# A change to a kernel

A Trainium2 kernel in raw Bass. Each change is traced through the code before it is run; then its result is given, and at the end why.

## The inputs

From the reference program:

~~~python
D_MODEL = 1024
BATCH = 1
SEQ = 128
DEPTH = 2
DEC_BATCH = 1
DEC_SEQ = 128
PAST_LEN = 128
GRID_W = 64
N_EVEN = (DEPTH + 1) // 2
N_ODD = DEPTH // 2
POOL_WINDOWS = (2, 4, 8, 16)
POOL_GROUPS = 4
POOL_GROUP_DIM = D_MODEL // 8
POOL_DIM = POOL_GROUPS * POOL_GROUP_DIM
HEAD_DIM = 64
N_Q_HEADS = (D_MODEL // 2) // HEAD_DIM
N_KV_HEADS = 2
Q_PER_KV = N_Q_HEADS // N_KV_HEADS
Q_DIM = N_Q_HEADS * HEAD_DIM
KV_DIM = N_KV_HEADS * HEAD_DIM
ATTN_WINDOW = 128
ATTN_BLOCK = 128
ATTN_SCALE = HEAD_DIM ** -0.5
ROPE_BASE = 10000.0
ROPE_AXIS_DIM = HEAD_DIM // 2
IN_AB = POOL_DIM + Q_DIM + 2 * KV_DIM
MIX_AB = POOL_DIM + Q_DIM
CONV_DIM = D_MODEL
CONV_WIDTH = 31
N_GROUPS = 4
EXPERTS_PER_GROUP = 4
N_EXPERTS = N_GROUPS * EXPERTS_PER_GROUP
TOP_K_IN_GROUP = 2
EXPERT_HIDDEN = D_MODEL // 2
EPS = 1e-6
NEG_BIG = -1e30
kernel_name = "hybrid_pool_swa_conformer_hmoe_dit_step"
~~~

The reference program's inputs, by name, type and shape:

~~~text
x_prompt: float32 [1, 128, 1024]
x_sample: float32 [1, 128, 1024]
cache_k: float32 [1, 1, 128, 2, 64]
cache_v: float32 [1, 1, 128, 2, 64]
c: float32 [1, 1024]
c_ctx: float32 [1024]
w_ada: float32 [2, 1024, 6144]
b_ada: float32 [2, 6144]
norm_mix_g: float32 [2, 1024]
norm_ffn_g: float32 [2, 1024]
w_in_ab: float32 [1, 1024, 1280]
pool_w: float32 [1, 4, 128, 128]
pool_scale: float32 [1, 512]
attn_sink: float32 [1, 8]
w_out_ab: float32 [1, 1024, 1024]
conv_w1: float32 [1, 1024, 2048]
conv_b1: float32 [1, 2048]
conv_dw: float32 [1, 31, 1024]
conv_dw_b: float32 [1, 1024]
conv_ln_g: float32 [1, 1024]
conv_ln_b: float32 [1, 1024]
conv_w2: float32 [1, 1024, 1024]
conv_b2: float32 [1, 1024]
router_grp: float32 [2, 1024, 4]
router_exp: float32 [2, 4, 1024, 4]
moe_w1: float32 [2, 16, 1024, 512]
moe_w3: float32 [2, 16, 1024, 512]
moe_w2: float32 [2, 16, 512, 1024]
final_g: float32 [1024]
~~~

## The kernel

This version passes the check below. Parts that the changes do not touch are left out, as marked.

~~~python
from contextlib import ExitStack
# ... lines 2 to 7 stand in the diff
F32 = mybir.dt.float32
AX = mybir.AxisListType
D = 1024
DC = D // P
TG = 128
NT = 2 * TG
HD = 64
NH = 8
NE = 16
FF = 512
FC = FF // P
# ... lines 19 to 27 left out
TAP_CHUNKS = 4
QUAD = 4
QUADS = (TAPS + 1) // QUAD
# ... lines 31 to 33 left out
def last_taps():
    done, count = [0] * TAP_CHUNKS, 0
    for n in range(2 * TAPS + STAGGER):
        if n < 2 * TAPS:
            count += 1
            done[2 * (n // TAPS)] = count
        if n >= STAGGER:
            count += 1
            done[2 * ((n - STAGGER) // TAPS) + 1] = count
    return done
# ... lines 44 to 55 stand in the diff
def ada_keys(l, *parts):
    return [("ada", l, 2 * p + h) for p in parts for h in range(2)]
# ... lines 58 to 77 left out
def place_tiles():
    slots = []
    for n, key in enumerate(STREAM):
# ... lines 81 to 88 left out
        else:
            slots.append(SLOTS - back % (SLOTS + 1))
    turns = [slots[:n + 1].count(s) for n, s in enumerate(slots)]
    before = [max((m for m in range(n) if slots[m] == s), default=None) for n, s in enumerate(slots)]
    before[slots.index(SPARE)] = TILE["out", 0, 0]
    return slots, turns, before
SLOT, TURN, BEFORE = place_tiles()
# ... lines 96 to 102 stand in the diff
        def sem(name):
            return ctx.enter_context(nc.semaphore(name))
        ps = ctx.enter_context(nc.psum_tensor("ps", [P, 8, 512], F32))
        psx = ps[:, 0:4, :].rearrange("p b (h t) -> p (b h) t", h=2)
# ... lines 107 to 113 left out
        cst = sb("cst", [P, C_W])
        ones = sb("ones", [P, P])
        xtok = sb("xtok", [P, 2, D])
        xT = sb("xT", [P, DC, NT])
        hT = sb("hT", [P, DC, NT])
        sq = sb("sq", [P, DC, NT])
# ... lines 120 to 156 left out
        work = sb("work", [P, 6144])
# ... lines 158 to 168 left out
        ushift = [flat[:, a:a + quad].rearrange("p (b g t) -> p b g t", b=4, g=2)
                  for flat, a in ((work, at), (work, at + quad), (tail, 0), (heads, 0))]
        conv = work[:, at + 2 * quad:at + 2 * quad + DC * NT].rearrange("p (c t) -> p c t", c=DC)
        block_taps = QUADS * P // QUAD
        qtap = [[flat[:, a + b * block_taps:a + (b + 1) * block_taps].rearrange("p (s q) -> p s q", s=QUADS)
                 for b in range(blocks)] for flat, a, blocks in (
                     (stage, 0, 4), (stage, 4 * block_taps, 4), (tail, quad, 3))]
# ... lines 176 to 182 stand in the diff
        hid = work[:, 18 * P:22 * P]
        hidT = work[:, 22 * P:26 * P].rearrange("p (f j) -> p f j", f=FC)
        ysel = work[:, 26 * P:34 * P]
        hperm = work[:, 6 * P:22 * P].rearrange("p (k t) -> p k t", k=DC)
# ... lines 187 to 192 stand in the diff
        lg = sb("lg", [P, 2, 20])
# ... lines 194 to 200 stand in the diff
        rest = sb("rest", [P, 2, 2])
        over = sb("over", [P, PAIRS])
        path = sb("path", [P, PAIRS], mybir.dt.int32)
        ident = cst[:, C_ID:C_ID + P]
        rot = cst[:, C_ROT:C_ROT + P]
        cos = cst[:, C_COS:C_COS + P]
        sin = cst[:, C_SIN:C_SIN + P]
# ... lines 208 to 213 stand in the diff
        slot_full = [sem(f"slot_full{s}") for s in range(SLOTS + 1)]
        tiles_used = sem("tiles_used")
# ... lines 216 to 228 left out
        s_xt = sem("s_xt")
# ... lines 230 to 242 left out
        ss_done = sem("ss_done")
# ... lines 244 to 283 left out
        y_zeroed = sem("y_zeroed")
        mask_ready = sem("mask_ready")
# ... lines 286 to 292 stand in the diff
        hsel_lo = [sem(f"hsel_lo_{r}") for r in ("round0", "round1", "again")]
# ... lines 294 to 300 left out
        ysel_done = [sem(f"ysel_done_round{r}") for r in range(2)]
        ysel_lo = [sem(f"ysel_lo_round{r}") for r in range(2)]
        ysel_hi = [sem(f"ysel_hi_round{r}") for r in range(2)]
        round_done = [sem(f"round_done{r}") for r in range(2)]
        pick_back = sem("pick_back")
# ... lines 306 to 311 left out
        dense_sil_ready = sem("dense_sil_ready")
# ... lines 313 to 319 stand in the diff
        s_out = sem("s_out")
# ... lines 321 to 328 left out
        def used(eng, key):
            eng.wait_ge(tiles_used, TILE[key] + 1)
        def product(eng, done, kind, l, k):
            if k % 4 < 2:
                eng.wait_ge(done, k // 4 + 1)
# ... lines 334 to 346 left out
        def _(sp):
            def load(key):
# ... lines 349 to 351 left out
                dst = place(n)[:, 0:DC * width].rearrange("p (k n) -> p k n", k=DC)
                if BEFORE[n] is not None:
                    sp.wait_ge(tiles_used, BEFORE[n] + 1)
                sp.dma_start(dst, src.rearrange("(k p) n -> p k n", p=P)).then_inc(slot_full[SLOT[n]], 16)
            for g, x in enumerate((x_prompt, x_sample)):
                sp.dma_start(xtok[:, g, :], x[0]).then_inc(s_x, 16)
# ... lines 358 to 360 left out
            def load_experts(l):
                first = TILE["w1", l, 0]
                def expert_tile(i, t, expert):
                    n = first + SLOTS * i + t
                    dst = place(n).rearrange("p (k n) -> p k n", k=FC if t >= 4 else DC)
                    src = (moe_w1, moe_w3, moe_w2)[t // 2][l, expert].rearrange("(p k) n -> p k n", p=P)
                    sp.dma_start(dst, src).then_inc(slot_full[SLOT[n]], 16)
                for i in range(PAIRS):
                    for t in range(SLOTS):
                        sp.wait_ge(tiles_used, BEFORE[first + SLOTS * i + t] + 1)
# ... lines 371 to 375 left out
            for g, y in enumerate((y_prompt, y_sample)):
                sp.wait_ge(out_ready[g], 2)
                sp.dma_start(y[0], xtok[:, g, :]).then_inc(s_out, 16)
            sp.wait_ge(s_out, 64)
        @block.tensor
        def _(pe):
            def mm(out, lhsT, rhs, start=True, stop=True):
                return nc.tensor.matmul(out, lhsT, rhs, start=start, stop=stop, skip_group_check=True)
            def ada_rows(keys, j):
# ... lines 385 to 392 left out
                last.then_inc(tiles_used, 1)
# ... lines 394 to 403 left out
            def column_sums(dst, src, ready, count, done):
# ... lines 405 to 407 left out
                last.then_inc(done, 1)
            def norm_sum(n, k):
                pe.wait_ge(sq_ready, DC * n + k + 1)
                last = mm(ps_norm, ones[:, :], sq[:, k, :], k == 0, k == DC - 1)
                if k == DC - 1:
                    last.then_inc(ss_done, 1)
# ... lines 414 to 450 left out
            def project(key, out, ready=None):
# ... lines 452 to 458 left out
                last.then_inc(tiles_used, 1)
# ... lines 460 to 470 left out
            last.then_inc(tiles_used, 1)
            pe.wait_ge(s_kv, 48)
            nc.tensor.transpose(ps[:, 4, NT + P:NT + 2 * P], cktok[:, :], ident).then_inc(qkv_done, 1)
# ... lines 474 to 476 left out
            mm(ps[:, 4, 0:P], rot, kT[:, 0, TG:NT]).then_inc(rot_done, 1)
# ... lines 478 to 526 left out
            for n in range(2):
# ... lines 528 to 539 left out
                last.then_inc(tiles_used, 1)
# ... lines 541 to 545 left out
            def gather(which, half):
                for k in range(4 * half, 4 * half + 4):
                    for g in range(2):
# ... lines 549 to 558 stand in the diff
                    if j == 0:
                        pe.wait_ge(hsel_lo[r], n + 1)
                        pe.wait_ge(mod_taken, (6, 9)[l])
                    else:
                        pe.wait_ge(spread_ready[r], n + 1)
# ... lines 564 to 572 stand in the diff
                            last = mm(ps[c, bank, :], hsel[:, k, c], w[u][:, k, :], k == 0, k == DC - 1)
                        if k == 0 and j == 2 and r == 0:
                            pe.wait_ge(hid_done[r], n * 2 + 1)
                            pe.sem_inc(tiles_used, 2)
# ... lines 577 to 582 stand in the diff
                        pe.wait_ge(hid_done[r], n * 2 + 2)
                        pe.sem_inc(tiles_used, 2)
                    if f % 2 == 0:
                        pe.wait_ge(hid_ready[r], n * 2 + (f // 2 + 1))
                    last = nc.tensor.transpose(ps[:, 6 + f // 2, (f % 2) * P:(f % 2 + 1) * P],
                                               hid[:, f * P:(f + 1) * P], ident)
# ... lines 589 to 595 stand in the diff
                    if ahead:
                        pe.wait_ge((hsel_lo, hsel_hi)[h][0], n + 2)
                    for f in range(FC):
                        if h == 0 and f % 2 == 0:
                            pe.wait_ge((hidT_lo[r], hidT_hi[r])[f // 2], n + 1)
                        for u in range(2):
# ... lines 602 to 617 stand in the diff
                w1, w3, w2 = experts_of(l, i)
                pe.wait_ge(mod_taken, (6, 9)[l])
                pe.wait_ge(y_zeroed, l + 1)
# ... lines 621 to 627 left out
                mm(ps[:, 4, :], ones[:, :], gate_diag).then_inc(gatebc_done, 1)
                pe.wait_ge(gatebc_ready, n + 1)
                for u in range(2):
# ... lines 631 to 640 left out
                    for f in range(FC):
                        pe.wait_ge(dense_act_ready, n * 2 * FC + (FC * u + f + 1))
                        for m in range(DC):
                            last = mm(psx[:, m, :], w2[u][:, f, m * P:(m + 1) * P], dense_act[:, f, :],
                                      False, True)
                last.then_inc(round_done[1], 1)
# ... lines 647 to 652 stand in the diff
                        gather(1, 0)
# ... lines 654 to 658 left out
                    with pe.Else():
                        beyond(l, i)
                        pe.sem_inc(spread_done[1], 1)
                        pe.sem_inc(gather_done[1], 2)
                        pe.sem_inc(turn_done[1], 2)
                        pe.sem_inc(ysel_done[1], 2)
                        pe.sem_inc(hid_done[1], 2)
                    pe.wait_ge(round_done[1], n + 1)
                    pe.wait_ge(pick_back, n + 1)
# ... lines 668 to 672 left out
            def moe(l, n):
# ... lines 674 to 694 left out
                mm(ps_rank[:, 2, :], ones[:, :], mask[:, 1, :], False, True).then_inc(rank_done, 1)
                pe.wait_ge(htok_ready, 4 * l + 4)
                pe.wait_ge(slot_ready, l + 1)
                pe.wait_ge(picked[0], l * (PAIRS + 1) + 1)
                gather(0, 0)
                gather(0, 1)
                for i in range(PAIRS):
# ... lines 702 to 706 left out
                    pe.sem_inc(spread_done[1], 1)
# ... lines 708 to 710 left out
                    pe.sem_inc(ysel_done[1], 2)
                    pe.sem_inc(hid_done[1], 2)
                    pe.sem_inc(round_done[1], 1)
# ... lines 714 to 721 left out
            for h in range(2):
# ... lines 723 to 737 left out
                pe.sem_inc(tiles_used, 2)
# ... lines 739 to 802 left out
        def _(act):
# ... lines 804 to 827 left out
            def squares(n, start, stop):
                for k in range(start, stop):
                    act.wait_ge(x_ready, DC * n + k + 1)
                    nc.scalar.activation(sq[:, k, :], xT[:, k, :], ACT.Square).then_inc(sq_ready, 1)
            def norm_act(n, shift, meanwhile=None, start=0):
# ... lines 833 to 835 left out
                act.wait_ge(ss_done, n + 1)
                nc.scalar.activation(root[:, :], ps_norm, ACT.Sqrt, bias=eps[:, 0:1],
                                     scale=1.0 / D).then_inc(root_ready, 1)
# ... lines 839 to 850 left out
            def take_part(keys):
# ... lines 852 to 855 left out
                nc.scalar.activation(part[:, n % 2, :], ps_part, ACT.Copy).then_inc(part_ready, 1)
# ... lines 857 to 863 left out
            nc.scalar.activation(apad[:, :, :, APAD:APAD + TG],
                                 psx[:, 0:4, :].rearrange("p c (g t) -> p c g t", g=2), ACT.Copy).then_inc(a_ready, 1)
            act.wait_ge(qkv_done, 1)
            nc.scalar.activation(kvctx[:, :], ps[:, 5, 0:2 * P], ACT.Copy).then_inc(kv_ready, 1)
            act.wait_ge(kv_ready, 1)
            act.dma_start(state_k[0, 0].rearrange("t h d -> t (h d)"), kvctx[:, 0:P]).then_inc(s_out, 16)
            act.dma_start(state_v[0, 0].rearrange("t h d -> t (h d)"), kvctx[:, P:2 * P]).then_inc(s_out, 16)
# ... lines 871 to 886 left out
            for b in (1, 3, 5):
                act.wait_ge(pt_done, b + 1)
                nc.scalar.activation(probsT[:, 4 * b:4 * b + 4, :], ps[:, b, :], ACT.Copy).then_inc(pt_ready, 1)
            act.wait_ge(pv_done, 1)
            nc.scalar.activation(mixT[:, 4:8, :], psx[:, 0:4, :], ACT.Copy).then_inc(mix_ready, 1)
            norm_act(1, (0, 24))
            take_part(ADA_ROOT[0])
            def take_low(which, count):
                act.wait_ge(gather_done[which], 2 * count + 1)
                nc.scalar.activation(hsel[:, 0:4, :], ps[:, 4, :].rearrange("p (k j) -> p k j", k=4),
                                     ACT.Copy).then_inc(hsel_lo[which], 1)
            def compact(l, i, r):
                n = i + l * PAIRS
                act.wait_ge(hid_done[r], n * 2 + 1)
                nc.scalar.activation(sil, ps[:, 6, :], ACT.Silu).then_inc(sil_ready[r], 1)
                if r == 0 and i + 1 < PAIRS:
                    take_low(0, n + 1)
# ... lines 904 to 911 stand in the diff
                for b in range(4):
                    last = nc.scalar.activation(hperm[:, 2 * b:2 * b + 2, :],
                                                ps[:, 4 + b, :].rearrange("p (k t) -> p k t", k=2), ACT.Copy)
# ... lines 915 to 922 left out
            def crowded(l, i):
                n = i + l * PAIRS
                with nc.body(f"act_crowded_{n}", parent=act_at[n], valid_engines=[mybir.EngineType.Activation]):
# ... lines 926 to 931 left out
                    with act.Else():
# ... lines 933 to 936 left out
                        act.sem_inc(ysel_lo[1], 1)
                    act.wait_ge(round_done[1], n + 1)
# ... lines 939 to 944 stand in the diff
                    nc.scalar.activation(htok[:, b // 2, :].rearrange("t (k p) -> t k p", k=DC)[:, :, rows],
                                         ps[:, b, :].rearrange("t (p k) -> t k p", k=DC),
                                         ACT.Copy).then_inc(htok_ready, 1)
# ... lines 948 to 950 left out
                last.then_inc(y_zeroed, 1)
                act.wait_ge(gexp_in, l + 1)
                nc.scalar.activation(rs[:, 2:4, :], rs[:, 0:2, :], ACT.Exp).then_inc(gexp_out, 1)
                nc.scalar.activation(rg[:, 1], rg[:, 0], ACT.Exp).then_inc(gexp_out, 1)
                act.wait_ge(slot_ready, l + 1)
                take_low(0, l * PAIRS)
                for i in range(PAIRS):
# ... lines 958 to 966 left out
                    act.sem_inc(ysel_lo[1], 1)
# ... lines 968 to 1001 left out
            nc.scalar.activation(mean[:, :], ps[:, 0, 0:NT], ACT.Copy, scale=1.0 / D).then_inc(mean_ready, 1)
            load_sqrt()
            for k in range(DC):
                act.wait_ge(cent_ready, k + 1)
                nc.scalar.activation(sq[:, k, :], conv[:, k, :], ACT.Square).then_inc(csq_ready, 1)
            act.wait_ge(var_done, 1)
            nc.scalar.activation(root[:, :], ps[:, 1, 0:NT], ACT.Sqrt, bias=eps[:, 0:1],
                                 scale=1.0 / D).then_inc(croot_ready, 1)
            for k in range(DC):
                act.wait_ge(cn_ready, k + 1)
                nc.scalar.activation(hT[:, k, :], conv[:, k, :], ACT.Silu, bias=vec[:, V_LNB + k:V_LNB + k + 1],
                                     scale=vec[:, V_LNG + k:V_LNG + k + 1]).then_inc(cs_ready, 1)
# ... lines 1014 to 1027 left out
            for b in range(3):
                act.wait_ge(out_t, b + 1)
                nc.scalar.activation(xtok[:, b // 2, (b % 2) * 512:(b % 2 + 1) * 512], ps[:, b, :],
                                     ACT.Copy).then_inc(out_ready[b // 2], 1)
# ... lines 1032 to 1038 left out
        def _(pool):
# ... lines 1040 to 1050 left out
            pool.dma_start(rows_dw[:, :], conv_dw[0, :, 0:D // 2]).then_inc(s_rows_dw, 16)
            whole = QUAD * (QUADS - 1)
            for j in range(QUAD):
                s = QUADS if j < TAPS - whole else QUADS - 1
                pool.dma_start(rows_q[0:s, :, j, :],
                               conv_dw[0, j:j + QUAD * (s - 1) + 1:QUAD, D // 2:D].rearrange(
                                   "s (n c) -> s n c", c=P // QUAD)).then_inc(s_rows_dw, 16)
# ... lines 1058 to 1060 left out
            pool.sem_inc(small_issued, 1)
# ... lines 1062 to 1068 stand in the diff
            src, at = apad, 0
            for n in range(4):
                step = 1 << n
                length = AL - 2 * step + 1
                dst = asum[:, n % 2]
                nc.gpsimd.tensor_tensor(dst[:, n:4, :, 0:length], src[:, n:4, :, 0:length],
                                        src[:, n:4, :, step:step + length], ALU.add).then_inc(s_pool, 1)
                pool.wait_ge(s_pool, 3 * n + 1)
                lo = APAD - WINDOWS[n] // 2
                nc.gpsimd.tensor_tensor(mean4[:, :, :], dst[:, n, :, lo:lo + TG],
                                        icnt[:, n:n + 1, :].to_broadcast([P, 2, TG]), ALU.mult).then_inc(s_pool, 1)
                pool.wait_ge(s_pool, 3 * n + 2)
                last = nc.gpsimd.tensor_tensor(apad[:, n, :, APAD:APAD + TG], mean4[:, :, :],
                                               apad[:, n, :, APAD:APAD + TG], ALU.subtract).then_inc(s_pool, 1)
# ... lines 1083 to 1094 stand in the diff
            V = nc.vector
            def link(ins):
                chain[0] += 1
                ins.then_inc(s_dve, 1)
                dve.wait_ge(s_dve, chain[0])
# ... lines 1100 to 1132 left out
            for k in range(DC):
                dve.wait_ge(s_xt, k // 2 + 1)
                V.tensor_copy(xT[:, k, :], psx[:, k, :]).then_inc(x_ready, 1)
# ... lines 1136 to 1156 left out
            V.tensor_copy(qT, psx[:, 4:8, :]).then_inc(qraw_ready, 1)
# ... lines 1158 to 1171 left out
            V.tensor_tensor(qT[:, :, TG:NT], rt[:, 0:4, :], rt2[:, 0:4, :], ALU.add).then_inc(qk_ready, 1)
# ... lines 1173 to 1182 left out
            V.tensor_scalar(nmax[:, :, :], nmax[:, :, :], -1.0, None, ALU.mult).then_inc(nmax_ready, 1)
            dve.wait_ge(nmax_ready, 1)
            V.tensor_tensor(esink[:, :, :], nmax[:, :, :], sink[:, :].unsqueeze(1).to_broadcast([P, 2, NH]),
                            ALU.add).then_inc(nmax_ready, 1)
# ... lines 1187 to 1213 left out
            def wide(v, n=4):
                return v.unsqueeze(2).to_broadcast([P, 2, n])
            def route(l):
# ... lines 1217 to 1224 left out
                sel = rg[:, 3].unsqueeze(3).to_broadcast([P, 2, 4, 4])
# ... lines 1226 to 1237 left out
                V.tensor_tensor(mask[:, :, :].rearrange("p g (a e) -> p g a e", a=4), sel,
                                rg[:, 11].unsqueeze(2).to_broadcast([P, 2, 4, 4]), ALU.mult).then_inc(mask_ready, 1)
# ... lines 1240 to 1242 left out
                link(V.scalar_tensor_tensor(out=slot[:, :, 0:NE], in0=ps_rank[:, 0:2, :], scalar=1.0,
                                            in1=mask[:, :, :], op0=ALU.add, op1=ALU.mult))
                V.tensor_scalar(slot[:, :, 0:NE], slot[:, :, 0:NE], -1.0, None, ALU.add)
                link(V.tensor_reduce(crowd[:, :], ps_rank[:, 2, :].rearrange("p (i u) -> p i u", u=2), AX.X, ALU.max))
                link(V.tensor_scalar(over[:, :], crowd[:, :], LIMITS[1], None, ALU.is_gt))
# ... lines 1248 to 1254 stand in the diff
                link(V.tensor_tensor(t0, t0, gsum, ALU.mult))
                link(V.reciprocal(t0, t0))
                link(V.tensor_tensor(rs[:, 9], rs[:, 2], t0, ALU.mult))
                link(V.tensor_tensor(rs[:, 10], rs[:, 3], t0, ALU.mult))
# ... lines 1259 to 1299 stand in the diff
                    f = slice(2 * h, 2 * h + 2)
                    V.tensor_tensor(hid[:, h * 2 * P:(h + 1) * 2 * P].rearrange("s (f p) -> s f p", f=2),
# ... lines 1302 to 1314 stand in the diff
                                                   scalar=CAP - 0.5, in1=gate[:, :, 2 * i:2 * i + 2],
                                                   op0=ALU.is_gt, op1=ALU.mult)
                link_rest.then_inc(rest_ready, 1)
                dve.wait_ge(rest_ready, n + 1)
                shape = [P, 2, 2, TG]
                V.tensor_tensor(gate_diag.rearrange("p (u g) t -> p u g t", u=2),
                                ident.unsqueeze(1).unsqueeze(1).to_broadcast(shape),
                                rest[:, :, :].rearrange("p g u -> p u g").unsqueeze(
                                    3).to_broadcast(shape), ALU.mult).then_inc(gdiag_ready, 1)
# ... lines 1324 to 1327 left out
                for u in range(2):
                    for m in range(FC):
                        turn = FC * u + m + 1
                        dve.wait_ge(dense_sil_ready, n * 2 * FC + turn)
                        V.tensor_tensor(dense_sil[:, m, :], dense_sil[:, m, :], gatebc[:, u, :],
                                        ALU.mult).then_inc(gated, 1)
                        dve.wait_ge(gated, n * 2 * FC + turn)
                        V.tensor_tensor(dense_act[:, m, :], dense_sil[:, m, :], ps[:, 4 + m, NT:2 * NT],
                                        ALU.mult).then_inc(dense_act_ready, 1)
            def crowded(l, i):
                n = i + l * PAIRS
# ... lines 1339 to 1346 stand in the diff
                        dve.sem_inc(gdiag_ready, 1)
                        dve.sem_inc(gatebc_ready, 1)
                        dve.sem_inc(dense_act_ready, 2 * FC)
                        dve.sem_inc(gated, 2 * FC)
# ... lines 1351 to 1359 stand in the diff
                        dve.sem_inc(hidT_hi[1], 1)
                        dve.sem_inc(ysel_hi[1], 1)
                    dve.wait_ge(round_done[1], n + 1)
                    take_high(2, n)
                    dve.br(f"dve_round_{n}")
            def experts(l):
# ... lines 1366 to 1371 left out
                take_high(0, l * PAIRS)
                for i in range(PAIRS):
                    n = i + l * PAIRS
                    way = dve.value_load(path[0:1, i:i + 1], min_val=0, max_val=2)
                    dve_at[n] = nc.cur_bb
# ... lines 1377 to 1385 stand in the diff
                    dve.sem_inc(hid_ready[1], 2)
                    dve.sem_inc(hidT_hi[1], 1)
                    dve.sem_inc(ysel_hi[1], 1)
# ... lines 1389 to 1393 left out
                    dve.br(f"dve_round_{n}")
# ... lines 1395 to 1401 stand in the diff
            norm_dve(2, lambda k, g: gain[:, 1, 0, k, g:g + 1])
            V.memset(upad[:, :, :, 0:HALF], 0.0)
            link(V.memset(upad[:, :, :, HALF + TG:UL], 0.0))
            def quad_taps(j, a, b):
                shape = [P, QUADS, P // QUAD]
# ... lines 1407 to 1413 left out
            def glu(m):
                dve.wait_ge(sig_ready, m + 1)
                gates = sq[:, m, :].rearrange("p (g t) -> p g t", g=2)
                V.scalar_tensor_tensor(out=upad[:, m, :, HALF:HALF + TG] if m < TAP_CHUNKS else gates,
                                       in0=ps[:, m % 6, 0:NT].rearrange("p (g t) -> p g t", g=2),
                                       scalar=vec[:, V_CB1 + m:V_CB1 + m + 1], in1=gates,
                                       op0=ALU.add, op1=ALU.mult).then_inc(u_ready, 1)
            count = [0]
            upto = [0] * TAP_CHUNKS
            def tap(k, t):
                if t == 0:
                    dve.wait_ge(u_ready, k + 1)
                    V.tensor_scalar(cv[k], upad[:, k, :, 0:TG], dw[:, k, 0:1], vec[:, V_DWB + k:V_DWB + k + 1],
                                    ALU.mult, ALU.add).then_inc(tap_done, 1)
                else:
                    dve.wait_ge(tap_done, upto[k])
                    V.scalar_tensor_tensor(out=cv[k], in0=upad[:, k, :, t:t + TG], scalar=dw[:, k, t:t + 1],
                                           in1=cv[k], op0=ALU.mult, op1=ALU.add).then_inc(tap_done, 1)
# ... lines 1432 to 1449 left out
            for k in range(DC):
                V.tensor_tensor(conv[:, k, :], conv[:, k, :], rstd[:, :], ALU.mult).then_inc(cn_ready, 1)
            take_mod(1, 2, 4)
            residual(3, sq, 1, 2, lambda k: dve.wait_ge(yb_ready, k + 1))
# ... lines 1454 to 1459 left out
            for g in range(2):
                t = slice(g * TG, (g + 1) * TG)
                link(V.reciprocal(rstd[:, t], root[:, t]))
                for k in range(DC):
                    V.scalar_tensor_tensor(out=hT[:, k, t], in0=xT[:, k, t], scalar=vec[:, V_FIN + k:V_FIN + k + 1],
                                           in1=rstd[:, t], op0=ALU.mult, op1=ALU.mult).then_inc(hpre_ready, 1)
            dve.wait_ge(out_t, 4)
            V.tensor_copy(xtok[:, 1, 512:1024], ps[:, 3, :]).then_inc(out_ready[1], 1)
# ... lines 1468 to 1473 left out
def shape_constants():
    t = np.zeros((P, C_W), np.float32)
    t[:, C_ID:C_ID + P] = np.eye(P, dtype=np.float32)
    axis, half = HD // 2, HD // 4
# ... lines 1478 to 1484 left out
    tok = np.arange(TG)
# ... lines 1486 to 1493 left out
    t[:, C_IOTA:C_IOTA + 2 * CAP] = np.arange(2 * CAP, dtype=np.float32)
# ... lines 1495 to 1500 stand in the diff
        t[:, C_CNT + w * P:C_CNT + (w + 1) * P] = (1.0 / count).astype(np.float32)
# ... lines 1502 to 1508 left out
def kernel(**inputs):
# ... lines 1510 to 1512 left out
    arrays, args = {}, []
    for name in INPUTS:
        a = np.ascontiguousarray(inputs[name])
        arrays[f"in_{name}"] = a
# ... lines 1517 to 1522 stand in the diff
    result = run_bass_kernel_spmd(nc, [arrays], core_ids=[0])
    return tuple(result.results[0][f"out_{name}"] for name, _ in OUTPUTS)
~~~

## The check

Each version is built for the chip and then run in the instruction-level simulator with its race detector on. The run must end, and the outputs must be finite and agree with the reference within bounds. A version can fail by a data race, a semaphore race, a deadlock, NaN or inf, wrong values, a read of memory that it has not written, or a refusal by the build. The simulator fills memory that was never written with NaN and refuses most reads of bytes that still belong to an earlier tile.

## Change 1, to the kernel above

~~~diff
--- before.py
+++ after.py
@@ -2,6 +2,7 @@
 import numpy as np
 import concourse.bass as bass
 from concourse import mybir
+from concourse.bass import IndirectOffsetOnAxis
 P = 128
 ALU = mybir.AluOpType
 ACT = mybir.ActivationFunctionType
@@ -44,12 +45,16 @@
 last_tap = last_taps()
 SLOTS = 6
 PAIRS = NE // 2
+SENT = PAIRS - 1
 CAP = 64
 LIMITS = (CAP + 0.5, 2 * CAP + 0.5)
 TW = 512
 C_ID, C_ROT, C_COS, C_SIN, C_CNT, C_SEL, C_IOTA, C_UPPER, C_FIRST, C_QUAD = (
     0, 128, 256, 384, 512, 1024, 1036, 1164, 1292, 1296)
-C_W = 1296 + P // QUAD
+C_TOKEN = 1296 + P // QUAD
+C_W = C_TOKEN + 2
+ROWS = 2 * NT
+NOWHERE = 2 * ROWS
 V_NMIX, V_NFFN, V_FIN, V_CB1, V_DWB, V_LNG, V_LNB, V_CB2, V_PSC, V_CCTX, V_C = (
     0, 16, 32, 40, 56, 64, 72, 80, 88, 92, 100)
 V_ROWS = 108
@@ -96,7 +101,7 @@
 def backbone(nc, x_prompt, x_sample, cache_k, cache_v, c, c_ctx, w_ada, b_ada, norm_mix_g, norm_ffn_g,
              w_in_ab, pool_w, pool_scale, attn_sink, w_out_ab, conv_w1, conv_b1, conv_dw, conv_dw_b,
              conv_ln_g, conv_ln_b, conv_w2, conv_b2, router_grp, router_exp, moe_w1, moe_w3, moe_w2,
-             final_g, shape_consts, y_prompt, y_sample, state_k, state_v):
+             final_g, shape_consts, yrows, y_prompt, y_sample, state_k, state_v):
     with ExitStack() as ctx:
         def sb(name, shape, dt=F32):
             return ctx.enter_context(nc.sbuf_tensor(name, shape, dt))
@@ -176,7 +181,6 @@
         qtap[2].append(stage[:, 8 * block_taps:9 * block_taps].rearrange("p (s q) -> p s q", s=QUADS))
         qtap.append(qtap[0])
         pick = work[:, 0:2 * P].rearrange("p (g j) -> p g j", g=2)
-        pick_gate = work[:, 2 * P:4 * P].rearrange("p (g j) -> p g j", g=2)
         spread = work[:, 4 * P:6 * P]
         hsel = work[:, 6 * P:14 * P].rearrange("p (k j) -> p k j", k=DC)
         sil = work[:, 14 * P:18 * P]
@@ -187,6 +191,8 @@
         gate_diag = work[:, 34 * P:38 * P].rearrange("p (n t) -> p n t", n=4)
         gatebc = work[:, 38 * P:42 * P].rearrange("p (u t) -> p u t", u=2)
         htok = xtok
+        ysum = xtok
+        yadd = sq[:, :, :].rearrange("p k t -> p (k t)").rearrange("p (g d) -> p g d", g=2)
         eps = sb("eps", [P, 1])
         early = sb("early", [P, 1])
         mean4 = sb("mean4", [P, 2, TG])
@@ -194,7 +200,10 @@
         r1 = sb("r1", [P, 2, 16])
         rg = sb("rg", [P, 12, 2, 4])
         rs = sb("rs", [P, 12, 2])
-        gate = sb("gate", [P, 2, NE + 2])
+        send = sb("send", [P, 2, 2, NE])
+        target, gate = send[:, :, 0, :], send[:, :, 1, :]
+        row_gate = sb("row_gate", [P, 1])
+        row_at = [sb(f"row_at{n}", [P, 1], mybir.dt.int32) for n in range(2)]
         slot = sb("slot", [P, 2, NE + 2])
         mask = sb("mask", [P, 2, NE])
         crowd = sb("crowd", [P, PAIRS])
@@ -208,6 +217,7 @@
         sel = cst[:, C_SEL:C_SEL + 2 * ADA_MOST]
         first = cst[:, C_FIRST:C_FIRST + 4]
         quad_id = cst[:, C_QUAD:C_QUAD + P // QUAD]
+        token = cst[:, C_TOKEN:C_TOKEN + 2]
         iota = cst[:, C_IOTA:C_IOTA + 2 * CAP]
         upper = cst[:, C_UPPER:C_UPPER + P]
         icnt = cst[:, C_CNT:C_CNT + 4 * P].rearrange("p (w t) -> p w t", w=4)
@@ -286,7 +296,12 @@
         rank_done = sem("rank_done")
         htok_done = sem("htok_done")
         htok_ready = sem("htok_ready")
-        pick_ready = [sem(f"pick_ready_round{r}") for r in range(2)]
+        gates_ready = sem("gates_ready")
+        s_zero = sem("s_zero")
+        zero_ready = sem("zero_ready")
+        y_sent = sem("y_sent")
+        y_back = [sem(f"y_back{g}") for g in range(2)]
+        y_summed = sem("y_summed")
         spread_done = [sem(f"spread_done_round{r}") for r in range(2)]
         spread_ready = [sem(f"spread_ready_round{r}") for r in range(2)]
         gather_done = [sem(f"gather_done_{r}") for r in ("round0", "round1", "again")]
@@ -313,7 +328,6 @@
         dense_act_ready = sem("dense_act_ready")
         picked = [sem(f"picked_round{r}") for r in range(2)]
         gated = sem("gated")
-        picked_back = sem("picked_back")
         rest_ready = sem("rest_ready")
         out_t = sem("out_t")
         out_ready = [sem(f"out_ready{g}") for g in range(2)]
@@ -549,10 +563,16 @@
                         last = mm(ps[:, 4 + half, (k % 4) * P:(k % 4 + 1) * P],
                                   htok[:, g, k * P:(k + 1) * P], pick[:, g, :], g == 0, g == 1)
                 last.then_inc(gather_done[which], 1)
+            def add_sent(l, g):
+                pe.wait_ge(y_zeroed, l + 1)
+                pe.wait_ge(y_summed, 2 * l + g + 1)
+                for m in range(DC):
+                    mm(psx[:, m, g * TG:(g + 1) * TG], ysum[:, g, m * P:(m + 1) * P], ident, False, True)
             def compact(l, i, r):
                 n = i + l * PAIRS
                 w1, w3, w2 = experts_of(l, i)
                 ahead = r == 0 and i + 1 < PAIRS
+                sent = r == 0 and i < SENT
                 for w, bank, j in ((w1, 6, 0), (w3, 7, 2)):
                     tile_landed(l, i, j)
                     tile_landed(l, i, j + 1)
@@ -564,9 +584,13 @@
                     for k in range(DC):
                         if j == 0 and k == 4:
                             pe.wait_ge(hsel_hi[r], n + 1)
-                            pe.wait_ge(pick_ready[r], n + (l + 1 if r == 0 else 1))
+                            pe.wait_ge(gates_ready, l + 1)
+                            if not sent:
+                                for g in range(2):
+                                    nc.tensor.transpose(ps[:, 7, g * TG:(g + 1) * TG], pick[:, g, :], ident)
                             for g in range(2):
-                                last = nc.tensor.transpose(ps[:, 7, g * TG:(g + 1) * TG], pick_gate[:, g, :], ident)
+                                last = mm(ps[:, 7, NT:NT + 4].rearrange("p (s u) -> p s u", s=2), pick[:, g, :],
+                                          send[:, g, :, 2 * i:2 * i + 2], g == 0, g == 1)
                             last.then_inc(spread_done[r], 1)
                         for u in range(2):
                             c = slice(CAP * u, CAP * u + CAP)
@@ -577,6 +601,7 @@
                     last.then_inc(hid_done[r], 1)
                 if ahead:
                     pe.wait_ge(picked[0], n + l + 2)
+                    pe.wait_ge(ysel_lo[0], n)
                     gather(0, 0)
                 for f in range(FC):
                     if f == 2 and r == 0:
@@ -589,7 +614,10 @@
                     if f % 2:
                         last.then_inc(turn_done[r], 1)
                 if ahead:
+                    pe.wait_ge(ysel_hi[0], n)
                     gather(0, 1)
+                elif r == 0:
+                    add_sent(l, 0)
                 tile_landed(l, i, 4)
                 tile_landed(l, i, 5)
                 for h in range(2):
@@ -602,16 +630,20 @@
                             c = slice(CAP * u, CAP * u + CAP)
                             last = mm(ps[c, 4 + h, :], hidT[:, f, c], w2[u][:, f, h * 512:(h + 1) * 512],
                                       f == 0, f == FC - 1)
-                    last.then_inc(ysel_done[r], 1)
+                    if h == 0 or r == 1:
+                        last.then_inc(ysel_done[r], 1)
+                    else:
+                        last.then_inc(tiles_used, 2)
+                if sent:
+                    return
+                if r == 0:
+                    add_sent(l, 1)
                 pe.wait_ge(y_zeroed, l + 1)
                 pe.wait_ge(ysel_lo[r], n + 1)
                 for m in range(DC):
                     if m == 4:
                         pe.wait_ge(ysel_hi[r], n + 1)
                     last = mm(psx[:, m, :], ysel[:, m * P:(m + 1) * P], spread, False, True)
-                    if m == 0 and r == 0:
-                        pe.wait_ge(ysel_done[r], n * 2 + 2)
-                        pe.sem_inc(tiles_used, 2)
                 last.then_inc(round_done[r], 1)
             def beyond(l, i):
                 n = i + l * PAIRS
@@ -647,6 +679,8 @@
             def crowded(l, i):
                 n = i + l * PAIRS
                 with nc.body(f"pe_crowded_{n}", parent=pe_at[n], valid_engines=[mybir.EngineType.PE]):
+                    pe.wait_ge(ysel_lo[0], n)
+                    pe.wait_ge(ysel_hi[0], n)
                     way = pe.value_load(path[0:1, i:i + 1], min_val=0, max_val=2)
                     with pe.If(way == 1):
                         pe.wait_ge(picked[1], n + 1)
@@ -904,8 +938,11 @@
                 act.wait_ge(turn_done[r], n * 2 + 1)
                 nc.scalar.activation(hidT[:, 0:2, :], ps[:, 6, 0:2 * P].rearrange("p (f j) -> p f j", f=2),
                                      ACT.Copy).then_inc(hidT_lo[r], 1)
-                act.wait_ge(ysel_done[r], n * 2 + 1)
-                nc.scalar.activation(ysel[:, 0:512], ps[:, 4, :], ACT.Copy).then_inc(ysel_lo[r], 1)
+                act.wait_ge(ysel_done[r], n * (2 if r else 1) + 1)
+                act.wait_ge(spread_ready[r], n + 1)
+                act.wait_ge(y_sent, 16 * (i + l * SENT))
+                nc.scalar.activation(ysel[:, 0:512], ps[:, 4, :], ACT.Identity,
+                                     scale=row_gate[:, 0:1]).then_inc(ysel_lo[r], 1)
             def beyond(l, i):
                 n = i + l * PAIRS
                 act.wait_ge(hperm_done, n + 1)
@@ -939,6 +976,7 @@
                     take_low(2, n)
                     act.br(f"act_round_{n}")
             def moe_act(l):
+                act.wait_ge(s_zero, 32)
                 for b in range(4):
                     act.wait_ge(htok_done, 4 * l + b + 1)
                     rows = slice((b % 2) * 64, (b % 2 + 1) * 64)
@@ -1062,7 +1100,6 @@
             nc.gpsimd.memset(csil[:, :, :], 0.0).then_inc(s_fill, 1)
             nc.gpsimd.memset(ones[:, :], 1.0)
             nc.gpsimd.memset(eps[:, :], EPS)
-            nc.gpsimd.memset(gate[:, :, :], 0.0)
             nc.gpsimd.memset(slot[:, :, :], -1.0).then_inc(s_fill, 1)
             nc.gpsimd.memset(apad[:, :, :, :], 0.0).then_inc(s_fill, 1)
             pool.wait_ge(a_ready, 1)
@@ -1083,12 +1120,39 @@
                 pool.wait_ge(s_pool, 3 * n + 3)
                 src = dst
             pool.sem_inc(pooled_ready, 1)
-            pool.wait_ge(round_done[0], PAIRS)
+            pool.wait_ge(s_xt, 4)
+            nc.gpsimd.memset(xtok[:, 0, :], 0.0).then_inc(zero_ready, 1)
+            pool.wait_ge(zero_ready, 1)
+            for l in range(2):
+                pool.dma_start(yrows[l].rearrange("(p k) d -> p k d", k=ROWS // P),
+                               xtok[:, 0:1, :].to_broadcast([P, ROWS // P, D])).then_inc(s_zero, 16)
+            pool.wait_ge(s_zero, 32)
+            def send_rows(l):
+                for i in range(SENT):
+                    n = i + l * PAIRS
+                    pool.wait_ge(ysel_lo[0], n + 1)
+                    pool.wait_ge(ysel_hi[0], n + 1)
+                    nc.gpsimd.indirect_dma_start(yrows[l], IndirectOffsetOnAxis(ap=row_at[n % 2][:, 0:1], axis=0),
+                                                 ysel, None, bounds_check=ROWS - 1,
+                                                 oob_is_err=False).then_inc(y_sent, 16)
+            def fetch_rows(l):
+                pool.wait_ge(ss_done, 2 * l + 2)
+                pool.wait_ge(spread_done[0], (l + 1) * PAIRS)
+                pool.wait_ge(y_sent, 16 * SENT * (l + 1))
+                for g in range(2):
+                    for c, dst in enumerate((ysum, yadd)):
+                        a = c * NT + g * TG
+                        pool.dma_start(dst[:, g, :], yrows[l][a:a + TG, :]).then_inc(y_back[g], 16)
+            send_rows(0)
+            fetch_rows(0)
+            pool.wait_ge(round_done[0], 1)
             pool.wait_ge(s_out, 32)
             for u in ushift:
                 nc.gpsimd.memset(u[:, :, :, 0:HALF], 0.0)
                 last = nc.gpsimd.memset(u[:, :, :, HALF + TG - QUAD + 1:QL], 0.0)
             last.then_inc(pads_ready, 1)
+            send_rows(1)
+            fetch_rows(1)
         @block.vector
         def _(dve):
             chain = [0]
@@ -1248,7 +1312,11 @@
                 V.scalar_tensor_tensor(out=path[:, :], in0=crowd[:, :], scalar=LIMITS[0], in1=over[:, :],
                                        op0=ALU.is_gt, op1=ALU.add).then_inc(slot_ready, 1)
                 dve.wait_ge(slot_ready, l + 1)
-                choose_pick(l, 0, 0, (picked[0], l * (PAIRS + 1) + 1))
+                choose(l, 0, 0, (picked[0], l * (PAIRS + 1) + 1))
+                link(V.tensor_tensor(target.rearrange("p g (a e) -> p g a e", a=4), sel,
+                                     rg[:, 9].unsqueeze(2).to_broadcast([P, 2, 4, 4]), ALU.mult))
+                V.scalar_tensor_tensor(out=target, in0=target, scalar=float(NT), in1=wide(token, NE),
+                                       op0=ALU.mult, op1=ALU.add)
                 dve.wait_ge(gexp_out, 2 * l + 2)
                 link(V.tensor_reduce(gsum, rg[:, 1], AX.X, ALU.add))
                 link(V.tensor_tensor(t0, rs[:, 2], rs[:, 3], ALU.add))
@@ -1259,41 +1327,52 @@
                 link(V.tensor_tensor(rg[:, 7], rg[:, 7], wide(rs[:, 9]), ALU.mult))
                 link(V.tensor_tensor(rg[:, 9], rg[:, 9], wide(rs[:, 10]), ALU.mult))
                 link(V.tensor_tensor(rg[:, 10], rg[:, 7], rg[:, 9], ALU.add))
-                link(V.tensor_tensor(gate[:, :, 0:NE].rearrange("p g (a e) -> p g a e", a=4), sel,
-                                     rg[:, 10].unsqueeze(2).to_broadcast([P, 2, 4, 4]), ALU.mult))
-                choose_gate(0, pick_ready[0])
-            def choose_pick(l, i, r, chosen):
+                V.tensor_tensor(gate.rearrange("p g (a e) -> p g a e", a=4), sel,
+                                rg[:, 10].unsqueeze(2).to_broadcast([P, 2, 4, 4]),
+                                ALU.mult).then_inc(gates_ready, 1)
+            def choose(l, i, r, chosen):
                 shape = [P, 2, 2, CAP]
                 e = slice(2 * i, 2 * i + 2)
                 V.tensor_tensor(pick.rearrange("p g (u j) -> p g u j", u=2),
                                 iota[:, r * CAP:(r + 1) * CAP].unsqueeze(1).unsqueeze(1).to_broadcast(shape),
                                 slot[:, :, e].unsqueeze(3).to_broadcast(shape), ALU.is_equal).then_inc(chosen[0], 1)
                 dve.wait_ge(chosen[0], chosen[1])
-            def choose_gate(i, done):
-                shape = [P, 2, 2, CAP]
-                e = slice(2 * i, 2 * i + 2)
-                V.tensor_tensor(pick_gate.rearrange("p g (u j) -> p g u j", u=2),
-                                pick.rearrange("p g (u j) -> p g u j", u=2),
-                                gate[:, :, e].unsqueeze(3).to_broadcast(shape), ALU.mult).then_inc(done, 1)
-            def choose(l, i, r, chosen, done):
-                choose_pick(l, i, r, chosen)
-                choose_gate(i, done)
             def take_high(which, count):
                 dve.wait_ge(gather_done[which], 2 * count + 2)
                 V.tensor_copy(hsel[:, 4:8, :], ps[:, 5, :].rearrange("p (k j) -> p k j", k=4)).then_inc(
                     hsel_hi[which], 1)
+            def sum_sent(l, g):
+                dve.wait_ge(y_back[g], 32 * (l + 1))
+                V.tensor_tensor(ysum[:, g, :], ysum[:, g, :], yadd[:, g, :], ALU.add).then_inc(y_summed, 1)
             def compact(l, i, r):
                 n = i + l * PAIRS
+                sent = r == 0 and i < SENT
                 dve.wait_ge(spread_done[r], n + 1)
-                V.tensor_copy(spread, ps[:, 7, 0:NT]).then_inc(spread_ready[r], 1)
+                dve.wait_ge(ysel_lo[0], n)
+                dve.wait_ge(ysel_hi[0], n)
+                if r == 0:
+                    dve.wait_ge(ysel_lo[1], n + 1)
+                    dve.wait_ge(ysel_hi[1], n + 1)
+                if sent:
+                    if i > 1:
+                        dve.wait_ge(y_sent, 16 * (i - 1 + l * SENT))
+                    else:
+                        dve.wait_ge(y_sent, 16 * l * SENT)
+                    for u in range(2):
+                        j = slice(CAP * u, CAP * u + CAP)
+                        V.tensor_scalar(row_at[n % 2][j, :], ps[j, 7, NT + u:NT + u + 1], float(NOWHERE), None, ALU.add)
+                else:
+                    V.tensor_copy(spread, ps[:, 7, 0:NT])
+                for u in range(2):
+                    j = slice(CAP * u, CAP * u + CAP)
+                    last = V.tensor_copy(row_gate[j, :], ps[j, 7, NT + 2 + u:NT + 3 + u])
+                last.then_inc(spread_ready[r], 1)
                 if r:
-                    dve.wait_ge(pick_ready[1], n + 1)
-                    choose(l, i, 0, (picked_back, n + 1), pick_back)
+                    choose(l, i, 0, (pick_back, n + 1))
                 elif i + 1 < PAIRS:
-                    choose(l, i + 1, 0, (picked[0], l * (PAIRS + 1) + i + 2), pick_ready[0])
+                    choose(l, i + 1, 0, (picked[0], l * (PAIRS + 1) + i + 2))
                 else:
                     dve.sem_inc(picked[0], 1)
-                    dve.sem_inc(pick_ready[0], 1)
                 dve.wait_ge(sil_ready[r], n + 1)
                 dve.wait_ge(hid_done[r], n * 2 + 2)
                 for h in range(2):
@@ -1302,13 +1381,23 @@
                                     sil.rearrange("s (p f) -> s f p", f=FC)[:, f, :],
                                     ps[:, 7, :].rearrange("s (p f) -> s f p", f=FC)[:, f, :],
                                     ALU.mult).then_inc(hid_ready[r], 1)
+                if r == 0 and i == SENT:
+                    sum_sent(l, 0)
                 dve.wait_ge(turn_done[r], n * 2 + 2)
                 V.tensor_copy(hidT[:, 2:4, :], ps[:, 7, 0:2 * P].rearrange("p (f j) -> p f j", f=2)).then_inc(
                     hidT_hi[r], 1)
                 if r == 0 and i + 1 < PAIRS:
                     take_high(0, n + 1)
-                dve.wait_ge(ysel_done[r], n * 2 + 2)
-                V.tensor_copy(ysel[:, 512:1024], ps[:, 5, :]).then_inc(ysel_hi[r], 1)
+                elif r == 0:
+                    sum_sent(l, 1)
+                if r:
+                    dve.wait_ge(ysel_done[1], n * 2 + 2)
+                else:
+                    used(dve, ("w2", l, 2 * i + 1))
+                dve.wait_ge(spread_ready[r], n + 1)
+                dve.wait_ge(y_sent, 16 * (i + l * SENT))
+                V.tensor_scalar(ysel[:, 512:1024], ps[:, 5, :], row_gate[:, 0:1], None,
+                                ALU.mult).then_inc(ysel_hi[r], 1)
             def beyond(l, i):
                 n = i + l * PAIRS
                 link_rest = V.scalar_tensor_tensor(out=rest[:, :, :], in0=slot[:, :, 2 * i:2 * i + 2],
@@ -1339,8 +1428,7 @@
                 with nc.body(f"dve_crowded_{n}", parent=dve_at[n], valid_engines=[mybir.EngineType.DVE]):
                     way = dve.value_load(path[0:1, i:i + 1], min_val=0, max_val=2)
                     with dve.If(way == 1):
-                        dve.wait_ge(pick_ready[0], l * (PAIRS + 1) + i + 1)
-                        choose(l, i, 1, (picked[1], n + 1), pick_ready[1])
+                        choose(l, i, 1, (picked[1], n + 1))
                         take_high(1, n)
                         compact(l, i, 1)
                         dve.sem_inc(rest_ready, 1)
@@ -1351,9 +1439,7 @@
                     with dve.Else():
                         beyond(l, i)
                         dve.sem_inc(picked[1], 1)
-                        dve.sem_inc(picked_back, 1)
                         dve.sem_inc(pick_back, 1)
-                        dve.sem_inc(pick_ready[1], 1)
                         dve.sem_inc(spread_ready[1], 1)
                         dve.sem_inc(hsel_hi[1], 1)
                         dve.sem_inc(hid_ready[1], 2)
@@ -1377,9 +1463,7 @@
                     dve.br_eq(way, 0, on_true=f"dve_fits_{n}", on_false=f"dve_crowded_{n}")
                     nc.switch_bb(f"dve_fits_{n}", parent=dve_at[n])
                     dve.sem_inc(picked[1], 1)
-                    dve.sem_inc(picked_back, 1)
                     dve.sem_inc(pick_back, 1)
-                    dve.sem_inc(pick_ready[1], 1)
                     dve.sem_inc(spread_ready[1], 1)
                     dve.sem_inc(hsel_hi[1], 1)
                     dve.sem_inc(hsel_hi[2], 1)
@@ -1395,7 +1479,7 @@
                     nc.switch_bb(f"dve_round_{n}", parent=dve_at[n])
                     dve.wait_ge(pick_back, n + 1)
                     compact(l, i, 0)
-                dve.wait_ge(round_done[0], (l + 1) * PAIRS)
+                dve.wait_ge(round_done[0], l + 1)
             route(0)
             experts(0)
             residual(2, psx, 0, 5, lambda k: None)
@@ -1495,6 +1579,8 @@
     t[:, C_FIRST:C_FIRST + 4] = (4.0, 3.0, 2.0, 1.0)
     t[:, C_UPPER:C_UPPER + P] = np.triu(np.ones((P, P), np.float32), 1)
     t[:, C_QUAD:C_QUAD + P // QUAD] = np.tile(np.eye(P // QUAD, dtype=np.float32), (QUAD, 1))
+    for g in range(2):
+        t[:, C_TOKEN + g] = g * TG + tok - NOWHERE
     for w, size in enumerate(WINDOWS):
         lo, hi = size // 2, size - size // 2 - 1
         count = np.clip(tok + hi + 1, 0, TG) - np.clip(tok - lo, 0, TG)
@@ -1517,6 +1603,7 @@
         args.append(nc.dram_tensor(f"in_{name}", a.shape, mybir.dt.from_np(a.dtype), kind="ExternalInput").ap())
     arrays["in_shape_consts"] = shape_constants()
     args.append(nc.dram_tensor("in_shape_consts", (P, C_W), F32, kind="ExternalInput").ap())
+    args.append([nc.dram_tensor(f"yrows{l}", (ROWS, D), F32, kind="Internal").ap() for l in range(2)])
     for name, shape in OUTPUTS:
         args.append(nc.dram_tensor(f"out_{name}", shape, F32, kind="ExternalOutput").ap())
     backbone(nc, *args)
~~~

### Trace

1. The diff in order.
- The constants add `SENT = 7`, `C_TOKEN`, `ROWS = 512` and `NOWHERE = 1024`. `C_W` grows by 2 and `yrows` becomes a parameter.
- `pick_gate` goes. `ysum = xtok` and `yadd` (a view of `sq`) come.
- `gate` becomes half of `send` [P,2,2,16]. `row_gate` and two int32 `row_at` tiles are new.
- Semaphores: `pick_ready` (2) and `picked_back` go. `gates_ready`, `s_zero`, `zero_ready`, `y_sent`, `y_back` (2) and `y_summed` come.
- PE: `add_sent`, a 4-column matmul into bank 7, `ysel_lo/hi[0]` waits before gathers, `tiles_used` raised by the last w2 matmul, an early return for sent pairs.
- ACT: `ysel` low half scaled by `row_gate`, new waits, `s_zero` before `htok`.
- Pool: zero fill of `yrows`, `send_rows`, `fetch_rows`.
- DVE: `target`, one `choose`, `sum_sent`, `row_at`/`row_gate` writes, changed waits.
- Host: token columns, two Internal DRAM tensors.

2. Indices. `target` is second-choice flag × 256 + (g·128 + tok − 1024), built from `rg[:, 9]` before the line that multiplies `rg[:, 9]` by its weight. The bank 7 matmul sums `pick`ᵀ · `send`, at most one token per slot. A filled slot yields row − 1024, an empty one 0, and adding `NOWHERE` gives 0..511 or 1024. `bounds_check=ROWS - 1` with `oob_is_err=False` drops 1024. These integers are exact in fp32. `fetch_rows` reads `c*NT + g*TG`, the same layout. Each (token, choice) has one row, so no index in 0..511 repeats within a DMA, which meets the Trainium skill's warning on scatter indices.

3. Unsent rows. Do they hold NaN? Both `yrows` are zeroed from `xtok[:, 0]`, and Pool waits `s_zero` 32 before the first send. The memset waits `s_xt` 4, the count DVE uses for the last xT chunks. ACT waits `s_zero` 32 before writing `htok` over the zero source. Tokens of pair 7, or beyond slot 64, therefore read zero and come through the psx paths instead.

4. Bank 7. For a sent pair only columns 256..259 are written, `start` at g=0 and adding at g=1. The clear covers the whole bank, but the transposes before it need no more accumulation. PE waits `spread_ready[r]` n+1 before w3 enters bank 7, so DVE's reads finish first. With output viewed (s u), s=0 is target and s=1 is gate; partitions 64u.. read column u, as `NT + u` and `NT + 2 + u` say. The operands are fp32 SBUF into PSUM, and the per-partition scalars are [P,1] SBUF. Both are legal.

5. Counts of `ysel_done[0]`: one per pair now, and ACT waits n·1+1. Round 1 keeps two per pair, matching `sem_inc(ysel_done[1], 2)`. The high half waits `used(dve, ("w2", l, 2*i + 1))`, six tiles past the pair's first. PE gives 2 after w1, 2 after w3, 2 at w2's last matmul. The next `sem_inc` stands behind a `hid_done` wait on later matmuls, so order holds. Is `then_inc(tiles_used, 2)` on a matmul accepted? Other printed matmul increments are by 1, and the Trainium skill's key constraints say compute semaphores increment by 1. Whether the builder refuses 2 is not settled by the printed lines, so this remains a risk and not a finding.

6. Banks 4 and 5. With the early return for sent pairs, what stops the next gather from overwriting unread w2 output? At pair n, `gather(0, 0)` waits `ysel_lo[0]` n and `gather(0, 1)` waits `ysel_hi[0]` n, meaning pair n−1 is read. Pair 7 has no gather ahead. Its w2 waits `hidT_lo` and `hidT_hi`, which ACT and DVE, strict FIFO engines, issue after pair 6's `ysel` copies. `crowded` adds both waits before its gather.

7. `row_gate` and `row_at`. Pair n rewrites `row_gate` after `ysel_lo/hi[0]` n; round 0 also waits `[1]` n+1, supplied on every branch: fits, way 1 and Else. `row_at[n % 2]` at pair i waits 16·(i−1+7l). For i=2, l=0 that is 16, so send 0 has landed. For i=0 or 1 in layer 1 it is 112, all of layer 0.

8. `ysel` and `y_sent`. Writers at pair i wait 16·(i+7l): pair 0 waits 0, pair 3 waits 48, pair 7 waits 112. Send i is issued only after both halves of `ysel` i, so one DMA at a time uses `y_sent` and no mixing of partial increments can satisfy a wait. Round 1 writes `ysel` under the same wait, and round 0 follows `round_done[1]`. Whether the `dense_*` buffers overlap `ysel` while a send is in flight is decided by left-out lines.

9. `pick`. `choose(l, i + 1, 0, …)` follows `spread_done[0]` n+1, which completes after PE's gather and spread reads; matmuls complete in order. The round 1 choice follows `take_high(0, …)`, whose `gather_done[0]` 2n+2 covers the reads. `pick_back` comes once per branch. `picked[0]` reaches 9 in layer 0, and layer 1 starts at 10.

10. Gates. `target`'s second instruction has no `link`. Later linked DVE instructions separate it from the `gates_ready` increment on the `gate` write, and DVE is strict FIFO, so PE's wait l+1 covers both halves. Layer 1 rewrites `send` only after `round_done[0]` 1.

11. `fetch_rows` overwrites `xtok` and `sq`. `spread_done[0]` 8(l+1) comes after pair 7's gathers and any crowded path, so `htok` is dead. `ss_done` 2l+2 says the norm before the MoE has consumed `sq`. `y_back[g]` gets two DMAs of 16 per layer, and DVE waits 32(l+1). After `add_sent`, the path through `round_done[0]` and DVE's residual precedes reuse by norm 2.

12. Deadlock at pair 7. PE posts `spread_done` at k=4 of w1, before any sum wait. Pool needs only that and sends 0..6, whose `ysel` come from pair 6 or earlier. DVE does `hid`, `sum_sent(l, 0)`, `hidT`, `sum_sent(l, 1)`; PE does transposes, `add_sent(l, 0)`, w2, `add_sent(l, 1)`. No wait points backward. `y_summed` reaches 2l+1, then 2l+2. Pool's `round_done[0]` 1 and DVE's l+1 fit one increment per layer.

13. `add_sent` arithmetic. `ysum`ᵀ · identity gives [feature, token] in `psx`, start False on zeroed banks, where adding or overwriting agree. Pair 7 adds through `spread`, now ungated, with `ysel` gated: each weight is applied once.

14. Space. `work` is reused and the new tiles are tens of bytes per partition. Semaphores rise by four net. The totals cannot be formed from the printed lines, and growth is small.

15. Weighing. No printed line yields a fault. The riskiest new access is the DMA into `xtok` and `sq`, closed by `pool.wait_ge(spread_done[0], (l + 1) * PAIRS)` and the `ss_done` wait. What remains is the increment of 2 on a matmul, and left-out buffer layouts around a send in flight. The forecast is that the version passes.

Verdict before the run: it passes the check (chance of passing: 74 in 100).

### Result

The version passed the check. It also gave the right result on a Trainium2 chip.

## Why change 1 passed

A near version failed with a data race:

~~~text
PsumBankConflict: PSUM bank conflict (core 0): PE WRITE(ps) and the earlier Activation READ(ps) both use PSUM bank 4, partitions 0-31, and nothing orders them: the earlier instruction is Activation instruction #317 and engine PE is only synchronized with Activation instructions through #316.
Prior Instruction I-10023 : ACT Activation wait:S[y_sent]>=144 out=[dt.float32@work_set+3328:[[6144, 128], [1, 512]]] in=[dt.float32@ps_set+2048:[[4096, 128], [1, 512]], 0, dt.float32@row_gate_set:[[1, 128], [1, 1]], 0] func=ActivationFunctionType.Identity  update:S[ysel_lo_round0]++1
[cut]
~~~

From that version to this one:

~~~diff
--- before.py
+++ after.py
@@ -602,4 +602,5 @@
                 if ahead:
                     pe.wait_ge(picked[0], n + l + 2)
+                    pe.wait_ge(ysel_lo[0], n)
                     gather(0, 0)
                 for f in range(FC):
@@ -614,4 +615,5 @@
                         last.then_inc(turn_done[r], 1)
                 if ahead:
+                    pe.wait_ge(ysel_hi[0], n)
                     gather(0, 1)
                 elif r == 0:
@@ -678,4 +680,6 @@
                 n = i + l * PAIRS
                 with nc.body(f"pe_crowded_{n}", parent=pe_at[n], valid_engines=[mybir.EngineType.PE]):
+                    pe.wait_ge(ysel_lo[0], n)
+                    pe.wait_ge(ysel_hi[0], n)
                     way = pe.value_load(path[0:1, i:i + 1], min_val=0, max_val=2)
                     with pe.If(way == 1):
~~~

The weak place is PSUM bank 4 between pairs. A sent pair now returns before PE's waits on `ysel_lo[r]` and `ysel_hi[r]`, so nothing that PE itself does at its end shows that ACT has read the w2 output. The near run's message shows the result. `S[y_sent]>=144` equals 16·9, so the read is ACT's scaled copy of `ps[:, 4, :]` in layer 1, pair 2 (n = 10), and PE was ordered only through the ACT instruction before it.

The message does not name the PE write. It is likely in pair 11's `crowded` body: `gather(1, 0)`, or the first bank 4 write in `beyond`, which stands in left-out lines (after `hperm_done` ACT reads `ps[:, 4 + b, :]`). On that path the printed DVE code chooses the picks without waiting on `ysel_lo[0]`. The gathers in `compact` look covered anyway: DVE waits `ysel_lo[0]` and `ysel_hi[0]` n before it raises `spread_ready` and `picked[0]`, which PE awaits. Their two added waits are then likely spare; no run removes them alone.

Here `pe.wait_ge(ysel_lo[0], n)` and its `ysel_hi` partner open `crowded`. Before the change, the PE chain ended only after both `ysel` waits. The rule is the Trainium skill's PSUM page: two engines on one bank and quadrant must be ordered; collisions corrupt data there.

The trace in hindsight. The forecast was right. Step 6 decided it: it asked what stops an overwrite on banks 4 and 5 and found the waits, including "`crowded` adds both waits before its gather". It did not see that DVE's waits already cover the gathers in `compact`, and step 15 ranked the DMA into `xtok` as riskier than the place that broke. One statement is false: step 14 calls the new tiles tens of bytes per partition, but `send` alone is 64 fp32 values, 256 bytes. Less the old `gate` (144 bytes), and with `row_gate`, `row_at` and the two token columns, the growth is 132 bytes, still small. The build settles step 5's doubt about the increment of 2, since it accepted it. Step 8's overlap of `dense_*` with `ysel` rested on left-out lines; the passing runs show no fault there. Step 14 formed no space total; the build found space.

To carry over. When a change lets PE skip the waits that ended a round, check every later PE write to the freed PSUM bank on each branch, the crowded one included, for a wait that covers the other engine's last read.
